# A change to a kernel

A Trainium2 kernel in raw Bass. Each change is traced through the code before it is run; then its result is given, and at the end why.

## The inputs

From the reference program:

~~~python
D_MODEL = 1024
BATCH = 1
SEQ = 512
DEPTH = 2
CHUNK = 64
EPS = 1e-6
ATTN_HEADS = 8
ATTN_KV_HEADS = 2
HEAD_DIM = 64
WINDOW = 128
WINDOW_CHUNKS = WINDOW // CHUNK
ROPE_THETA = 10000.0
Q_WIDTH = ATTN_HEADS * HEAD_DIM
KV_WIDTH = ATTN_KV_HEADS * HEAD_DIM
POOL_WINDOWS = (2, 4, 8, 16)
POOL_GROUP = 128
POOL_WIDTH = len(POOL_WINDOWS) * POOL_GROUP
POOL_OUT_GROUP = D_MODEL // len(POOL_WINDOWS)
CONV_WIDTH = 512
CONV_KERNEL = 31
SC_WIDTH = 512
SC_KERNEL = 3
N_BRANCHES = 4
N_MOD = 9
D_FF = 2816
IN_WIDTH = Q_WIDTH + 2 * KV_WIDTH + POOL_WIDTH + 2 * CONV_WIDTH + 3 * SC_WIDTH
kernel_name = 'hybrid_chunk_causal_block'
_drawn_inputs = setup_inputs
def setup_inputs(seed: int = 0) -> dict:
    key = jax.random.key(seed)
    ks = list(jax.random.split(key, 40))
    nxt = iter(ks)
    def nrm(shape, scale):
        return jax.random.normal(next(nxt), shape, jnp.float32) * scale
    def gain(shape):
        return 1.0 + nrm(shape, 0.1)
    L = DEPTH
    x = nrm((BATCH, SEQ, D_MODEL), 1.0)
    c = nrm((BATCH, D_MODEL), 1.0)
    start = jax.random.randint(next(nxt), (BATCH, 1), 0, 1024, dtype=jnp.int32)
    positions = start + jnp.arange(SEQ, dtype=jnp.int32)[None, :]
    return {
        'x': x,
        'c': c,
        'positions': positions,
        'ada_w': nrm((L, D_MODEL, N_MOD * D_MODEL), 0.5 * D_MODEL ** -0.5),
        'ada_b': nrm((L, N_MOD * D_MODEL), 0.01),
        'ffn1_norm': gain((L, D_MODEL)),
        'ffn1_wi': nrm((L, D_MODEL, 2 * D_FF), D_MODEL ** -0.5),
        'ffn1_wo': nrm((L, D_FF, D_MODEL), D_FF ** -0.5),
        'mix_norm': gain((L, D_MODEL)),
        'w_in': nrm((L, D_MODEL, IN_WIDTH), D_MODEL ** -0.5),
        'w_gate': nrm((L, D_MODEL, N_BRANCHES * D_MODEL), D_MODEL ** -0.5),
        'b_gate': nrm((L, N_BRANCHES * D_MODEL), 0.01),
        'q_norm': gain((L, HEAD_DIM)),
        'k_norm': gain((L, HEAD_DIM)),
        'attn_sinks': nrm((L, ATTN_HEADS), 0.5),
        'attn_wo': nrm((L, Q_WIDTH, D_MODEL), Q_WIDTH ** -0.5),
        'pool_w': nrm((L, len(POOL_WINDOWS), POOL_GROUP, POOL_OUT_GROUP), POOL_GROUP ** -0.5),
        'pool_scale': gain((L, D_MODEL)),
        'conv_dw': nrm((L, CONV_KERNEL, CONV_WIDTH), CONV_KERNEL ** -0.5),
        'conv_db': nrm((L, CONV_WIDTH), 0.01),
        'conv_ln_g': gain((L, CONV_WIDTH)),
        'conv_ln_b': nrm((L, CONV_WIDTH), 0.01),
        'conv_wo': nrm((L, CONV_WIDTH, D_MODEL), CONV_WIDTH ** -0.5),
        'sc_w': nrm((L, SC_KERNEL, SC_WIDTH), SC_KERNEL ** -0.5),
        'sc_wo': nrm((L, SC_WIDTH, D_MODEL), SC_WIDTH ** -0.5),
        'w_o': nrm((L, D_MODEL, D_MODEL), D_MODEL ** -0.5),
        'ffn2_norm': gain((L, D_MODEL)),
        'ffn2_wi': nrm((L, D_MODEL, 2 * D_FF), D_MODEL ** -0.5),
        'ffn2_wo': nrm((L, D_FF, D_MODEL), D_FF ** -0.5),
    }
def setup_inputs(seed=0):
    import zlib
    import numpy as np
    out = dict(_drawn_inputs(seed))
    spreads = {}
    factors = {'ada_b': 3.196,
     'b_gate': 8.0,
     'q_norm': 8.0,
     'k_norm': 8.0,
     'attn_sinks': 8.0,
     'pool_scale': 2.7,
     'conv_db': 8.0,
     'conv_ln_g': 3.631,
     'conv_ln_b': 27.383,
     'ffn2_norm': 2.834}
    for name, (base, spread) in spreads.items():
        noise = np.random.default_rng([zlib.crc32(name.encode()), seed]).standard_normal(out[name].shape)
        drawn = base * np.exp(spread * noise) if base else spread * noise
        out[name] = __import__('jax').numpy.asarray(drawn.astype(out[name].dtype))
    for name, factor in factors.items():
        out[name] = (out[name] * factor).astype(out[name].dtype)
    return out
~~~

## The kernel

This version passes the check below. Parts that the changes do not touch are left out, as marked.

~~~python
from contextlib import ExitStack
import numpy as np
import concourse.bass as bass
from concourse import mybir
F32 = mybir.dt.float32
F32R = mybir.dt.float32r
I32 = mybir.dt.int32
ACT = mybir.ActivationFunctionType
ALU = mybir.AluOpType
AX = mybir.AxisListType
ENG = mybir.EngineType
P = 128
LAYERS = 2
T = 512
D = 1024
DK = D // P
FFN = 2816
FK = FFN // P
UNITS = FK // 2
EPS = 1e-6
HD = 64
CHUNK = 64
NCH = T // CHUNK
QT = 4
TAPS = 31
SC_TAPS = 3
# ... lines 27 to 32 stand in the diff
PROJ_TILES = 30
C_POOL = C_PROJ + PROJ_TILES
C_SC = C_POOL + 10
C_CONV = C_SC + 16
C_ATTN = C_CONV + 16
C_WO = C_ATTN + 16
C_FFN2 = C_WO + DK
C_FFN2_OUT = C_FFN2 + 2 * FK
CHUNKS = C_FFN2_OUT + FK
SLOTS = 4
assert CHUNKS % SLOTS == 0 and C_PROJ % SLOTS == 2 and C_SC % SLOTS == 2
# ... lines 44 to 50 stand in the diff
_at = 0
for _name, _n in (("gain", 3 * DK), ("b_gate", 4 * DK), ("pool_scale", DK), ("conv_w", 4 * TAPS), ("conv_b", 4),
# ... lines 53 to 85 left out
for _name, _times, _banks in USES:
# ... lines 87 to 92 stand in the diff
        return 4 if (c - C_POOL) % 5 == 4 else 8
    return 4 if C_SC <= c < C_WO and (c - C_SC) % 2 else 8
N_HALF = sum(tiles_of(c) == 4 for c in range(CHUNKS))
N_FULL = CHUNKS - N_HALF
class Signal:
    def __init__(self, nc, ctx, name, per_layer=0, start=0):
        self.sem = ctx.enter_context(nc.semaphore(name))
# ... lines 100 to 102 left out
class Bank(Signal):
# ... lines 104 to 106 left out
    def before(self, l, phase, time=0):
        return self(l, time + FIRST_USE[phase, self.b])
    def after(self, l, phase, time=0):
        return self(l, time + (FIRST_USE[phase, self.b] + 1))
def trunk_program(nc, io):
    ctx = ExitStack()
    with ctx:
# ... lines 114 to 122 left out
        h_hi = sb("h_hi", [P, DK, T], F32R)
        h_lo = sb("h_lo", [P, DK, T], F32R)
        tmp = [sb(f"tmp{i}", [P, T]) for i in range(4)]
        mats = sb("mats", [P, 4, P])
        ones, head_ones, half_turn, ident = (mats[:, i, :] for i in range(4))
# ... lines 128 to 131 left out
        eps = sb("eps", [P, 1])
        table_load = sb("table_load", [P, 1])
        mod_gain = sb("mod_gain", [P, DK])
        mod_shift = sb("mod_shift", [P, DK])
        mod_gate = sb("mod_gate", [P, DK])
# ... lines 137 to 174 left out
        ps = [ctx.enter_context(nc.psum_tensor(f"bank{b}", [P, T], F32)) for b in range(8)]
        def sig(name, per_layer=0, start=0):
            return Signal(nc, ctx, name, per_layer, start)
        loaded = [sig(f"loaded{s}", 16 * (CHUNKS // SLOTS)) for s in range(SLOTS)]
        hi_done = sig("hi_done", CHUNKS)
        split = sig("split", CHUNKS, SLOTS)
        used = sig("used", CHUNKS, SLOTS)
        bank = [Bank(nc, ctx, b) for b in range(8)]
# ... lines 183 to 192 left out
        out_stored = sig("out_stored")
# ... lines 194 to 199 left out
        ada_sum = sig("ada_sum", HALVES)
# ... lines 201 to 218 stand in the diff
        sc_out_ready = sig("sc_out_ready", 4)
# ... lines 220 to 259 left out
        def loop(engine, first, last):
            return nc.Fori(first, last, engines=(engine,), hint_back_edge=True)
        def tile(flat, i):
            return flat[:, bass.ds(i * T, T)]
        def mod_cols(l, which):
            return mods[:, bass.ds(l * (MODS * DK) + which * DK, DK)]
# ... lines 266 to 269 left out
        def _(sp):
# ... lines 271 to 279 left out
            def load(l, c, slot, full=None, half=None):
# ... lines 281 to 283 left out
                else:
                    sp.dma_start(raw[slot][:, 0:4, :], io["half"][l * N_HALF + half]).then_inc(loaded[slot].sem, 16)
            with loop(ENG.SP, 0, LAYERS) as l:
                for c in range(SLOTS):
                    load(l, c, c, c)
                sp.dma_start(par[:], io["par"][l]).then_inc(par_loaded.sem, 16)
                with loop(ENG.SP, 0, ADA_STEP) as u:
                    for j in range(SLOTS):
                        load(l, u * 4 + (SLOTS + j), j, u * 4 + (SLOTS + j))
                        for b in range(2):
                            piece = u * 8 + (2 * j + b)
                            sp.wait_ge(ada_free.sem, ada_free(l, piece - 1))
                            sp.dma_start(ada_buf[b][:], io["ada_rest"][l * (HALVES * PIECES) + piece]
                                         ).then_inc(ada_loaded[b].sem, 16)
# ... lines 298 to 304 stand in the diff
                    for j in range(SLOTS):
# ... lines 306 to 320 left out
                full += (C_WO - C_SC) // 2
                rest = CHUNKS - C_WO
                with loop(ENG.SP, 0, rest // SLOTS) as u:
                    for j in range(SLOTS):
# ... lines 325 to 343 stand in the diff
                                        whi[slot][:, 0:tiles, :].bitcast(F32), ALU.subtract).then_inc(split.sem, 1)
            with loop(ENG.Pool, 0, LAYERS) as l:
                with loop(ENG.Pool, 0, C_POOL // SLOTS) as u:
# ... lines 347 to 360 left out
        def _(act):
            def hi(l, c, slot, tiles=8):
                act.wait_ge(loaded[slot].sem, loaded[slot](l, (c - slot) * 4 + 16))
# ... lines 364 to 383 stand in the diff
                        c = c0 + 2 * p
                        hi(l, u * 4 + (c + 4), c % SLOTS)
                        nc.scalar.activation(tmp[p][:], ps[2 * p][:], ACT.Silu).then_inc(bank[2 * p].sem, 1)
                        hi(l, u * 4 + (c + 5), (c + 1) % SLOTS)
# ... lines 388 to 397 stand in the diff
                            for j in range(SLOTS):
# ... lines 399 to 411 stand in the diff
                act.wait_ge(cond_ready.sem, 1)
                act.wait_ge(ada_first_loaded[4 * g].sem, 16)
                nc.scalar.activation(ada_total[g][:], ada_now[g][:, 0, :], ACT.Copy,
                                     scale=cond[:, 0:1]).then_inc(ada_first_begun.sem, 1)
# ... lines 416 to 419 left out
            for i in range(2):
                act.wait_ge(angle_sin.sem, i + 1)
# ... lines 422 to 438 stand in the diff
                def sc_high(i):
                    act.wait_ge(sc_out_ready.sem, sc_out_ready(l, i + 1))
                    nc.scalar.activation(sc_hi[:, i, :], sc_out[:], ACT.Copy).then_inc(sc_hi_ready.sem, 1)
                for i in range(4):
# ... lines 443 to 446 left out
                    nc.scalar.activation(tmp[0][:], ps[b][:], ACT.Sigmoid).then_inc(bank[b].sem, 1)
                    step(j + 2)
                    b = (j + 2) % 4
                    nc.scalar.activation(tmp[1][:], ps[b][:], ACT.Copy).then_inc(bank[b].sem, 1)
# ... lines 451 to 456 left out
                def qk_root(n):
# ... lines 458 to 461 left out
                    nc.scalar.activation(tmp[2][:], ps[b][:], ACT.Sqrt, bias=eps[:, 0:1],
                                         scale=1.0 / HD).then_inc(bank[b].sem, 1)
# ... lines 464 to 519 left out
                def pair_step(l, p, name, c0, which, scores=False, split_merged=False, last=False):
                    if scores:
                        nc.scalar.activation(q_now[:], tile(q, p), ACT.Copy).then_inc(q_now_ready.sem, 1)
                    for e in range(2):
# ... lines 524 to 530 left out
                        if scores and e == 0:
                            act.wait_ge(neg_max.sem, neg_max(l, p + 1))
                            for ch in range(NCH):
                                b = 4 + ch // 4
                                first = CHUNK if ch == 0 else 0
                                ins = nc.scalar.activation(
                                    probs[:, ch, first:], ps[b][:, (ch % 4) * P + first:(ch % 4 + 1) * P], ACT.Exp,
                                    bias=soft[:, 1, ch:ch + 1], scale=HD ** -0.5, accum_out=soft[:, 2, ch:ch + 1])
                                if ch % 4 == 3:
                                    ins.then_inc(bank[b].sem, 1)
                            nc.scalar.activation(soft[:, 3, :], soft[:, 1, :], ACT.Exp,
                                                 bias=par_col("sink", p)).then_inc(exp_ready.sem, 1)
# ... lines 543 to 559 left out
                with loop(ENG.Activation, 0, 4) as p:
                    pair_step(l, p, "conv", C_CONV, 2)
                with loop(ENG.Activation, 0, 3) as p:
# ... lines 563 to 571 stand in the diff
            links = [0]
            def link(ins):
                links[0] += 1
# ... lines 575 to 580 stand in the diff
            a, turns = angle[0], angle[1]
            link(V.tensor_copy(a[:], angle_i[:]))
            link(V.tensor_scalar(a[:], a[:], glob[:, G_FREQ:G_FREQ + 1], None, ALU.mult))
            for unit in (4096.0, 1.0):
# ... lines 585 to 591 left out
            V.tensor_scalar(a[:], a[:], -1.0, TWO_PI / 4, ALU.mult, ALU.add).then_inc(angles_ready.sem, 1)
            for g in range(ADA_FIRST):
                for k in range(1, DK):
# ... lines 595 to 597 left out
                    link(V.scalar_tensor_tensor(ada_total[g][:], ada_now[g][:, k, :], cond[:, k:k + 1],
                                                ada_total[g][:], ALU.mult, ALU.add))
                V.sem_inc(ada_first_summed.sem, 1)
            dve.wait_ge(ada_first_ready.sem, 1)
            n = ADA_FIRST * DK
# ... lines 603 to 627 stand in the diff
                    dve.wait_ge(bank[2 * p].sem, bank[2 * p].after(l, f"ffn{f}", u))
                    V.tensor_tensor(tmp[2 + p][:], tmp[p][:], ps[2 * p + 1][:],
                                    ALU.mult).then_inc(bank[2 * p + 1].sem, 1)
                def low(u, p):
                    n = u * 2 + p
                    dve.wait_ge(act_hi_ready.sem, act_hi_ready(l, n + (f * FK + 1)))
                    V.tensor_tensor(tile(act_lo, n), tmp[2 + p][:], tile(act_hi, n).bitcast(F32),
                                    ALU.subtract).then_inc(act_ready.sem, 1)
# ... lines 636 to 655 left out
                def unit(u, store, more):
                    for p in range(2):
                        product(u, p)
                        if store[p]:
                            store_mods(u * 2 + (p - 1))
                        if more[p]:
                            ada(u * 2 + p)
                        low(u, p)
                if f == 0:
                    unit(0, (False, True), (True, True))
                    with loop(ENG.DVE, 1, ADA_STEP) as u:
                        unit(u, (True, True), (True, True))
                    unit(ADA_STEP, (True, False), (False, False))
                    unit(ADA_STEP + 1, (False, False), (False, False))
# ... lines 670 to 701 stand in the diff
                V.tensor_scalar(neg_sink[:], par[:, PAR["sink"]:PAR["sink"] + QT], -1.0, None,
                                ALU.mult).then_inc(pads_ready.sem, 1)
                dve.wait_ge(pads_ready.sem, pads_ready(l, 1))
                def proj_bank(j):
                    phase = ("proj", j // 4) if j < 28 else ("proj_tail", 0)
                    return j % 4, phase
                def read_by_scalar(j):
                    b, (phase, time) = proj_bank(j)
                    dve.wait_ge(bank[b].sem, bank[b].after(l, phase, time))
# ... lines 711 to 879 left out
                for b in range(4):
                    dve.wait_ge(o_hi_ready.sem, o_hi_ready(l, b + 1))
                    tokens = slice(P * b, P * b + P)
                    V.tensor_tensor(o_lo[:, :, tokens].rearrange("p i (c t) -> p c i t", c=2),
                                    ps[4 + b][:].rearrange("p (c i t) -> p c i t", c=2, i=QT),
                                    o_hi[:, :, tokens].bitcast(F32).rearrange("p i (c t) -> p c i t", c=2),
                                    ALU.subtract).then_inc(bank[4 + b].sem, 1)
# ... lines 887 to 889 left out
                with loop(ENG.DVE, 0, 4) as p:
                    for e in range(2):
                        merge(p, e, "attn", C_ATTN, 2 * DK)
# ... lines 893 to 902 stand in the diff
            for b in range(8):
                pe.sem_inc(bank[b].sem, 1)
            def product(out, slot, i, rhs_hi, rhs_lo, start, stop):
                nc.tensor.matmul(out, whi[slot][:, i, :], rhs_hi, start=start, stop=False)
                nc.tensor.matmul(out, whi[slot][:, i, :], rhs_lo, start=False, stop=False)
# ... lines 908 to 922 stand in the diff
                        pe.wait_ge(bank[2 * p + 1].sem, bank[2 * p + 1].before(l, f"ffn{f}", u))
                        pe.wait_ge(split.sem, split(l, u * 4 + (c + 2)))
# ... lines 925 to 932 stand in the diff
                                if k == DK - 1:
                                    mm.then_inc(used.sem, 1)
                def ada_sums(h):
                    pe.wait_ge(ada_free.sem, ada_free(l, (h + 1) * PIECES))
                    for m in range(4):
# ... lines 938 to 982 stand in the diff
                for m in range(DK):
                    col = g * DK + m
                    mm = nc.tensor.matmul(ps[7][:, col:col + 1], ada_total[g][:, P * m:P * m + P], ones[:, 0:1],
# ... lines 986 to 996 stand in the diff
                    pe.wait_ge(split.sem, split(l, c + 1))
# ... lines 998 to 1015 stand in the diff
                def head_norm(n):
                    b = NORM_BANK[n]
                    pe.wait_ge(bank[b].sem, bank[b].before(l, f"norm{n}"))
                    pe.wait_ge(qk_square.sem, qk_square(l, n + 1))
                    nc.tensor.matmul(ps[b][:], head_ones, tmp[n % 2][:], start=True, stop=True).then_inc(qk_norm.sem, 1)
                def turn(n):
                    b = ROPE_BANK[n]
                    pe.wait_ge(bank[b].sem, bank[b].before(l, f"rope{n}"))
# ... lines 1024 to 1026 left out
                def turn_v():
                    pe.wait_ge(bank[J_V % 4].sem, bank[J_V % 4].after(l, "proj", J_V // 4))
                    for b in (4, 5):
                        pe.wait_ge(bank[b].sem, bank[b].before(l, "v_turn"))
                    for ch in range(NCH):
                        mm = nc.tensor.transpose(ps[4 + ch // 4][:, (ch % 4) * P:(ch % 4 + 1) * P],
# ... lines 1033 to 1035 left out
                for j in range(J_K, PROJ_TILES):
                    phase, time = ("proj", j // 4) if j < 28 else ("proj_tail", 0)
# ... lines 1038 to 1115 left out
                for ch in range(NCH):
                    for g in range(2):
                        cols = (ch % 2) * QT * CHUNK
                        mm = nc.tensor.matmul(ps[4 + ch // 2][HD * g:HD * g + HD, cols:cols + QT * CHUNK],
# ... lines 1120 to 1122 left out
                mm.then_inc(pv_ready.sem, 1)
# ... lines 1124 to 1133 left out
                    pe.wait_ge(bank[b].sem, bank[b].after(l, "pv"))
# ... lines 1135 to 1141 stand in the diff
    f = {k: np.asarray(v) for k, v in inputs.items()}
# ... lines 1143 to 1151 left out
        for half in range(2):
            for c in range(FK // 2):
                yield out_chunk(wo, half, c)
    full, half, par = [], [], []
# ... lines 1156 to 1210 left out
def kernel(**inputs):
# ... lines 1212 to 1215 left out
    io = {name: nc.dram_tensor(name + "_in", a.shape, mybir.dt.from_np(a.dtype), kind="ExternalInput").ap()
          for name, a in arrays.items()}
    io["rope_scratch"] = nc.dram_tensor("rope_scratch", (P, 2, T), F32).ap()
# ... lines 1219 to 1222 left out
~~~

## The check

Each version is built for the chip and then run in the instruction-level simulator with its race detector on. The run must end, and the outputs must be finite and agree with the reference within bounds. A version can fail by a data race, a semaphore race, a deadlock, NaN or inf, wrong values, a read of memory that it has not written, or a refusal by the build. The simulator fills memory that was never written with NaN and refuses most reads of bytes that still belong to an earlier tile. The race detector takes semaphore waits and drains, with what follows from them, as order. Queue order serves between TensorE's matmuls and transposes, except in the row-tile case below; on another engine it does not order a compute instruction's write after an earlier compute instruction's read, whatever the distance. It also counts as data races, when nothing orders them, two engines on one PSUM bank and 32-partition quadrant, reads included; two matmuls from different row tiles of one tiling mode into one bank and quadrant; and two Pool instructions in which different Q7 cores both read or both write the same 16 partitions, the cores being counted from each operand's start partition. A wait on an engine's compute instruction covers its earlier compute instructions. Most reads of SBUF or PSUM bytes last written under another tensor's name are refused, padding included.

## Change 1, to the kernel above

~~~diff
--- before.py
+++ after.py
@@ -27,6 +27,14 @@
 WINDOWS = (2, 4, 8, 16)
 UPAD = 16
 MODS = 9
+TOKENS = {None: slice(0, T), 0: slice(0, T // 2), 1: slice(T // 2, T)}
+STEPS = [(m, None) for m in range(4)] + [(m, t) for t in range(2) for m in range(4, DK)]
+SUMS = [(m, t) for m, t in STEPS if 1 <= m <= 5]
+OUT_TILES = len(STEPS) - 2
+def through(steps, m, t):
+    return steps.index((m, t)) + 1
+def replaced(m, t):
+    return through(SUMS, max(1, m - 2), t if m >= 6 else None)
 C_FFN1 = 0
 C_FFN1_OUT = C_FFN1 + 2 * FK
 C_PROJ = C_FFN1_OUT + FK
@@ -44,7 +52,6 @@
 ADA_FIRST = 2
 ADA_STEP = 9
 ADA_GROUPS = ADA_FIRST + LAYERS * ADA_STEP
-SUMS = 5
 HALVES = 2 * ADA_STEP
 PIECES = 4
 PAR = {}
@@ -87,6 +94,7 @@
     for _b in _banks:
         FIRST_USE[_name, _b] = USES_OF[_b]
         USES_OF[_b] += _times
+TOTAL_BANK, RMS_BANK = ((3, 4), (3, 4), (4, 4)), ((2, 5), (2, 5), (5, 5))
 NORM_BANK, ROPE_BANK = (4, 5, 4, 5, 4), (6, 7, 6, 7, 6)
 def tiles_of(c):
     if C_POOL <= c < C_SC:
@@ -201,18 +209,19 @@
         mods_done = sig("mods_done", HALVES, 1)
         coef_ready = sig("coef_ready", 3)
         gate_coef = sig("gate_coef", 3)
-        square_ready = sig("square_ready", 3 * DK, DK)
-        square_summed = sig("square_summed", 3 * SUMS, SUMS)
-        norm_sum = sig("norm_sum", 3)
-        rms_ready = sig("rms_ready", 3)
-        inv_rms = sig("inv_rms", 3)
-        xn_ready = sig("xn_ready", 3 * DK)
-        h_hi_ready = sig("h_hi_ready", 3 * DK)
-        h_ready = sig("h_ready", 3 * DK)
+        square_ready = sig("square_ready", 3 * len(STEPS), len(STEPS))
+        square_summed = sig("square_summed", 3 * len(SUMS), len(SUMS))
+        norm_sum = sig("norm_sum", 3 * 2)
+        rms_ready = sig("rms_ready", 3 * 2)
+        inv_rms = sig("inv_rms", 3 * 2)
+        xn_ready = sig("xn_ready", 3 * 2 * DK)
+        h_hi_ready = sig("h_hi_ready", 3 * 2 * DK)
+        h_ready = sig("h_ready", 3 * 2 * DK)
         act_hi_ready = sig("act_hi_ready", 2 * FK)
         act_ready = sig("act_ready", 2 * FK)
-        out_tile = sig("out_tile", 3 * 6)
-        x_updated = sig("x_updated", 3 * DK)
+        out_tile = sig("out_tile", 3 * OUT_TILES)
+        x_updated = sig("x_updated", 3 * len(STEPS), len(STEPS))
+        x_begun = sig("x_begun", 2 * 4)
         pads_ready = sig("pads_ready", 1)
         conv_tap = sig("conv_tap", 4 * (TAPS + 1))
         sc_tap = sig("sc_tap", 4 * SC_TAPS)
@@ -298,7 +307,7 @@
                 with loop(ENG.SP, ADA_STEP + 1, 20) as u:
                     for j in range(SLOTS):
                         load(l, u * 4 + j, j, u * 4 + j)
-                sp.wait_ge(h_ready.sem, h_ready(l, DK + 1))
+                sp.wait_ge(h_ready.sem, h_ready(l, 3 * DK + 1))
                 sp.wait_ge(rope_stored.sem, 32)
                 sp.dma_start(rope_tab[:], io["rope_scratch"]).then_inc(rope_loaded.sem, 16)
                 with loop(ENG.SP, 20, C_POOL // SLOTS) as u:
@@ -325,19 +334,19 @@
                         load(l, u * 4 + (C_WO + j), (C_WO + j) % SLOTS, u * 4 + (full + j))
                 for j in range(rest // SLOTS * SLOTS, rest):
                     load(l, C_WO + j, (C_WO + j) % SLOTS, full + j)
-            for m in range(DK):
-                sp.wait_ge(x_updated.sem, x_updated(LAYERS - 1, 2 * DK + m + 1))
-                sp.dma_start(io["out"][:, m, :], x[:, m, :]).then_inc(out_stored.sem, 16)
-            sp.wait_ge(out_stored.sem, 16 * DK)
+            for m, t in STEPS:
+                sp.wait_ge(x_updated.sem, x_updated(LAYERS - 1, 2 * len(STEPS) + through(STEPS, m, t)))
+                sp.dma_start(io["out"][:, m, TOKENS[t]], x[:, m, TOKENS[t]]).then_inc(out_stored.sem, 16)
+            sp.wait_ge(out_stored.sem, 16 * len(STEPS))
         @block.gpsimd
         def _(pool):
             pool.sem_inc(split.sem, SLOTS)
-            for m in range(1, SUMS + 1):
-                pool.wait_ge(square_ready.sem, m + 1)
+            for m, t in SUMS:
+                pool.wait_ge(square_ready.sem, through(STEPS, m, t))
                 if m >= 2:
-                    pool.wait_ge(square_summed.sem, m - 1)
-                nc.gpsimd.tensor_tensor(tmp[2][:], tmp[0][:] if m == 1 else tmp[2][:], tmp[m % 2][:],
-                                        ALU.add).then_inc(square_summed.sem, 1)
+                    pool.wait_ge(square_summed.sem, through(SUMS, m, t) - 1)
+                nc.gpsimd.tensor_tensor(tmp[2][:, TOKENS[t]], tmp[0 if m == 1 else 2][:, TOKENS[t]],
+                                        tmp[m % 2][:, TOKENS[t]], ALU.add).then_inc(square_summed.sem, 1)
             def lo(l, c, slot, tiles=8):
                 pool.wait_ge(hi_done.sem, hi_done(l, c + 1))
                 nc.gpsimd.tensor_tensor(wlo[slot][:, 0:tiles, :], raw[slot][:, 0:tiles, :],
@@ -364,20 +373,41 @@
                 act.wait_ge(used.sem, used(l, c + (1 - SLOTS)))
                 nc.scalar.activation(whi[slot][:, 0:tiles, :], raw[slot][:, 0:tiles, :],
                                      ACT.Copy).then_inc(hi_done.sem, 1)
-            def norm(l, s):
-                act.wait_ge(norm_sum.sem, norm_sum(l, s + 1))
-                nc.scalar.activation(ps[5][:], ps[4][:], ACT.Sqrt, bias=eps[:, 0:1],
-                                     scale=1.0 / D).then_inc(rms_ready.sem, 1)
-                act.wait_ge(coef_ready.sem, coef_ready(l, s + 1))
-                for k in range(DK):
-                    n = s * DK + k
-                    act.wait_ge(xn_ready.sem, xn_ready(l, n + 1))
-                    if k >= 2:
-                        act.wait_ge(h_ready.sem, h_ready(l, n - 1))
-                    nc.scalar.activation(tmp[2 + k % 2][:], tmp[k % 2][:], ACT.Identity,
-                                         bias=mod_shift[:, k:k + 1], scale=mod_gain[:, k:k + 1])
-                    nc.scalar.activation(h_hi[:, k, :], tmp[k % 2][:], ACT.Identity, bias=mod_shift[:, k:k + 1],
-                                         scale=mod_gain[:, k:k + 1]).then_inc(h_hi_ready.sem, 1)
+            def squares(l, s, steps):
+                for m, t in steps:
+                    act.wait_ge(x_updated.sem, x_updated(l, s * len(STEPS) + through(STEPS, m, t)))
+                    if m >= 2:
+                        act.wait_ge(square_summed.sem, square_summed(l, s * len(SUMS) + replaced(m, t)))
+                    nc.scalar.activation(tmp[m % 2][:, TOKENS[t]], x[:, m, TOKENS[t]],
+                                         ACT.Square).then_inc(square_ready.sem, 1)
+            def norm(l, s, c0):
+                for t in range(2):
+                    tokens = TOKENS[t]
+                    if s > 0 and t == 0:
+                        squares(l, s - 1, STEPS[4:8])
+                    if t == 0:
+                        hi(l, c0, c0 % SLOTS)
+                    act.wait_ge(norm_sum.sem, norm_sum(l, 2 * s + t + 1))
+                    nc.scalar.activation(ps[RMS_BANK[s][t]][:, tokens], ps[TOTAL_BANK[s][t]][:, tokens], ACT.Sqrt,
+                                         bias=eps[:, 0:1], scale=1.0 / D).then_inc(rms_ready.sem, 1)
+                    if t == 0:
+                        hi(l, c0 + 1, (c0 + 1) % SLOTS)
+                        act.wait_ge(coef_ready.sem, coef_ready(l, s + 1))
+                    for k in range(DK):
+                        n = (2 * s + t) * DK + k
+                        act.wait_ge(xn_ready.sem, xn_ready(l, n + 1))
+                        if k >= 2:
+                            act.wait_ge(h_ready.sem, h_ready(l, n - 1))
+                        nc.scalar.activation(tmp[2 + k % 2][:, tokens], tmp[k % 2][:, tokens], ACT.Identity,
+                                             bias=mod_shift[:, k:k + 1], scale=mod_gain[:, k:k + 1])
+                        nc.scalar.activation(h_hi[:, k, tokens], tmp[k % 2][:, tokens], ACT.Identity,
+                                             bias=mod_shift[:, k:k + 1],
+                                             scale=mod_gain[:, k:k + 1]).then_inc(h_hi_ready.sem, 1)
+                        if t == 0 and k in (2, 5):
+                            c = c0 + 2 + k // 3
+                            hi(l, c, c % SLOTS)
+                        if s > 0 and t == 0 and k in (6, 7):
+                            squares(l, s - 1, STEPS[8:10] if k == 6 else STEPS[10:12])
             def ffn(l, f, c0):
                 with loop(ENG.Activation, 0, UNITS) as u:
                     for p in range(2):
@@ -388,10 +418,10 @@
                         act.wait_ge(bank[2 * p + 1].sem, bank[2 * p + 1].after(l, f"ffn{f}", u))
                         nc.scalar.activation(tile(act_hi, u * 2 + p), tmp[2 + p][:],
                                              ACT.Copy).then_inc(act_hi_ready.sem, 1)
-            def out_product(l, s, c0, n, last=False):
+            def out_product(l, s, c0, n):
                 for half in range(2):
                     c = c0 + half * n
-                    ahead = n - (SLOTS if last and half == 1 else 0)
+                    ahead = n - SLOTS * half
                     loops = ahead // SLOTS if ahead >= 2 * SLOTS else 0
                     if loops:
                         with loop(ENG.Activation, 0, loops) as u:
@@ -399,13 +429,9 @@
                                 hi(l, u * 4 + (c + 4 + j), (c + j) % SLOTS)
                     for j in range(loops * SLOTS, ahead):
                         hi(l, c + 4 + j, (c + j) % SLOTS)
-                    if half == 1:
-                        nc.scalar.activation(table_load[:], eps[:], ACT.Sqrt)
-                    for m in range(4 * half, 4 * half + 4):
-                        act.wait_ge(x_updated.sem, x_updated(l, s * DK + m + 1))
-                        if m >= 2:
-                            act.wait_ge(square_summed.sem, square_summed(l, s * SUMS + max(1, m - 2)))
-                        nc.scalar.activation(tmp[m % 2][:], x[:, m, :], ACT.Square).then_inc(square_ready.sem, 1)
+                    if half == 0:
+                        squares(l, s, STEPS[:4])
+                nc.scalar.activation(table_load[:], eps[:], ACT.Sqrt)
             act.wait_ge(glob_loaded.sem, 32)
             nc.scalar.activation(cond[:], glob[:, G_C:G_C + DK], ACT.Silu).then_inc(cond_ready.sem, 1)
             def begin_ada(g):
@@ -422,17 +448,16 @@
                 act.dma_start(io["rope_scratch"][:, i, :], angle[2 + i][:]).then_inc(rope_stored.sem, 16)
             begin_ada(1)
             act.wait_ge(x_loaded.sem, 32)
-            for m in range(DK):
+            for m, t in STEPS:
                 if m >= 2:
-                    act.wait_ge(square_summed.sem, max(1, m - 2))
-                nc.scalar.activation(tmp[m % 2][:], x[:, m, :], ACT.Square).then_inc(square_ready.sem, 1)
+                    act.wait_ge(square_summed.sem, replaced(m, t))
+                nc.scalar.activation(tmp[m % 2][:, TOKENS[t]], x[:, m, TOKENS[t]],
+                                     ACT.Square).then_inc(square_ready.sem, 1)
             with loop(ENG.Activation, 0, LAYERS) as l:
-                for c in range(SLOTS):
-                    hi(l, c, c)
-                norm(l, 0)
+                norm(l, 0, C_FFN1)
                 ffn(l, 0, C_FFN1)
                 out_product(l, 0, C_FFN1_OUT, UNITS)
-                norm(l, 1)
+                norm(l, 1, C_PROJ)
                 def step(j):
                     c = C_PROJ + j + SLOTS
                     hi(l, c, c % SLOTS, tiles_of(c))
@@ -563,9 +588,10 @@
                     pair_step(l, p, "attn", C_ATTN, 0, split_merged=True)
                 pair_step(l, 3, "attn", C_ATTN, 0, split_merged=True, last=True)
                 out_product(l, 1, C_WO, DK // 2)
-                norm(l, 2)
+                norm(l, 2, C_FFN2)
                 ffn(l, 1, C_FFN2)
-                out_product(l, 2, C_FFN2_OUT, UNITS, last=True)
+                out_product(l, 2, C_FFN2_OUT, UNITS)
+                squares(l, 2, STEPS[4:])
         @block.vector
         def _(dve):
             V = nc.vector
@@ -575,6 +601,7 @@
                 ins.then_inc(setup_step.sem, 1)
                 dve.wait_ge(setup_step.sem, links[0])
             dve.sem_inc(ada_free.sem, 2)
+            dve.sem_inc(x_updated.sem, len(STEPS))
             dve.sem_inc(merged_ready.sem, 1)
             link(V.memset(eps[:], EPS))
             dve.wait_ge(glob_loaded.sem, 32)
@@ -603,25 +630,74 @@
             V.tensor_tensor(mods[:, 0:n], ps[7][:, 0:n], glob[:, G_ADA_B:G_ADA_B + n],
                             ALU.add).then_inc(mods_done.sem, 1)
             dve.wait_ge(rope_stored.sem, 32)
-            def norm(l, s):
+            def add_square(l, s, m, t):
+                dve.wait_ge(square_ready.sem, square_ready(l, s * len(STEPS) + through(STEPS, m, t)))
+                if m >= 2:
+                    dve.wait_ge(square_summed.sem, square_summed(l, s * len(SUMS) + through(SUMS, m, t) - 1))
+                V.tensor_tensor(tmp[2][:, TOKENS[t]], tmp[0 if m == 1 else 2][:, TOKENS[t]],
+                                tmp[m % 2][:, TOKENS[t]], ALU.add).then_inc(square_summed.sem, 1)
+            def update(l, s, m, t):
+                b = m + 4 if m < 4 else m if s != 1 else m - 4
+                if s != 1 and m >= 4:
+                    dve.wait_ge(x_begun.sem, x_begun(l, s // 2 * 4 + m - 3))
+                V.scalar_tensor_tensor(x[:, m, TOKENS[t]], ps[b][:, TOKENS[t]], mod_gate[:, m:m + 1],
+                                       x[:, m, TOKENS[t]], ALU.mult, ALU.add).then_inc(x_updated.sem, 1)
+            def begin_update(l, s, c):
+                V.tensor_scalar(mod_gate[:], mod_cols(l, 3 * s + 2), 1.0 if s == 1 else 0.5, None,
+                                ALU.mult).then_inc(gate_coef.sem, 1)
+                dve.wait_ge(gate_coef.sem, gate_coef(l, s + 1))
+                for m in range(4):
+                    if m < 3:
+                        dve.wait_ge(out_tile.sem, out_tile(l, s * OUT_TILES + m + 1))
+                    else:
+                        dve.wait_ge(used.sem, used(l, c + 1))
+                    update(l, s, m, None)
+                    if m >= 2:
+                        add_square(l, s, m - 1, None)
+                add_square(l, s, 3, None)
+                if s != 1:
+                    dve.wait_ge(used.sem, used(l, c + 1 + UNITS - SLOTS))
+                    for m in range(4, DK):
+                        V.scalar_tensor_tensor(x[:, m, :], ps[m - 4][:], mod_gate[:, m:m + 1], x[:, m, :],
+                                               ALU.mult, ALU.add).then_inc(x_begun.sem, 1)
+            def end_update(l, s, t, c, tiles, adds):
+                for m in tiles:
+                    if (m, t) == STEPS[-1]:
+                        dve.wait_ge(used.sem, used(l, c + 1))
+                    else:
+                        dve.wait_ge(out_tile.sem, out_tile(l, s * OUT_TILES + through(STEPS, m, t) - 1))
+                    update(l, s, m, t)
+                for m in adds:
+                    add_square(l, s, m, t)
+            def norm(l, s, c=None):
                 dve.wait_ge(mods_done.sem, mods_done(l, HALVES if s else 0))
                 dve.wait_ge(par_loaded.sem, par_loaded(l, 16))
                 V.scalar_tensor_tensor(mod_gain[:], mod_cols(l, 3 * s + 1), 1.0,
                                        par[:, PAR["gain"] + s * DK:PAR["gain"] + s * DK + DK], ALU.add, ALU.mult)
                 V.tensor_copy(mod_shift[:], mod_cols(l, 3 * s)).then_inc(coef_ready.sem, 1)
-                dve.wait_ge(rms_ready.sem, rms_ready(l, s + 1))
-                V.reciprocal(ps[5][:], ps[5][:]).then_inc(inv_rms.sem, 1)
-                dve.wait_ge(inv_rms.sem, inv_rms(l, s + 1))
-                for k in range(DK + 1):
-                    n = s * DK + k
-                    if k < DK:
-                        if k >= 2:
-                            dve.wait_ge(h_hi_ready.sem, h_hi_ready(l, n - 1))
-                        V.tensor_tensor(tmp[k % 2][:], x[:, k, :], ps[5][:], ALU.mult).then_inc(xn_ready.sem, 1)
-                    if k >= 1:
-                        dve.wait_ge(h_hi_ready.sem, h_hi_ready(l, n))
-                        V.tensor_tensor(h_lo[:, k - 1, :], tmp[2 + (k - 1) % 2][:],
-                                        h_hi[:, k - 1, :].bitcast(F32), ALU.subtract).then_inc(h_ready.sem, 1)
+                for t in range(2):
+                    tokens = TOKENS[t]
+                    if s > 0 and t == 0:
+                        end_update(l, s - 1, t, c, range(4, DK), (4, 5))
+                    dve.wait_ge(rms_ready.sem, rms_ready(l, 2 * s + t + 1))
+                    inv = ps[RMS_BANK[s][t]][:, tokens]
+                    V.reciprocal(inv, inv).then_inc(inv_rms.sem, 1)
+                    dve.wait_ge(inv_rms.sem, inv_rms(l, 2 * s + t + 1))
+                    for k in range(DK + 1):
+                        if s > 0 and t == 0 and k in (4, 6):
+                            end_update(l, s - 1, 1, c, (k, k + 1), ())
+                        n = (2 * s + t) * DK + k
+                        if k < DK:
+                            if k >= 2:
+                                dve.wait_ge(h_hi_ready.sem, h_hi_ready(l, n - 1))
+                            V.tensor_tensor(tmp[k % 2][:, tokens], x[:, k, tokens], inv,
+                                            ALU.mult).then_inc(xn_ready.sem, 1)
+                        if k >= 1:
+                            dve.wait_ge(h_hi_ready.sem, h_hi_ready(l, n))
+                            V.tensor_tensor(h_lo[:, k - 1, tokens], tmp[2 + (k - 1) % 2][:, tokens],
+                                            h_hi[:, k - 1, tokens].bitcast(F32), ALU.subtract).then_inc(h_ready.sem, 1)
+                    if s > 0 and t == 0:
+                        end_update(l, s - 1, 1, c, (), (4, 5))
             def ffn(l, f, c0):
                 def product(u, p):
                     dve.wait_ge(used.sem, used(l, u * 4 + (c0 + 2 * p + 2)))
@@ -670,32 +746,11 @@
                 else:
                     with loop(ENG.DVE, 0, UNITS) as u:
                         unit(u, (False, False), (False, False))
-            def add_square(l, s, m):
-                dve.wait_ge(square_ready.sem, square_ready(l, s * DK + m + 1))
-                if m >= 2:
-                    dve.wait_ge(square_summed.sem, square_summed(l, s * SUMS + m - 1))
-                V.tensor_tensor(tmp[2][:], tmp[0][:] if m == 1 else tmp[2][:], tmp[m % 2][:],
-                                ALU.add).then_inc(square_summed.sem, 1)
-            def out_product(l, s, c0, n):
-                V.tensor_scalar(mod_gate[:], mod_cols(l, 3 * s + 2), 1.0 if s == 1 else 0.5, None,
-                                ALU.mult).then_inc(gate_coef.sem, 1)
-                dve.wait_ge(gate_coef.sem, gate_coef(l, s + 1))
-                for half in range(2):
-                    for i in range(4):
-                        m = 4 * half + i
-                        if i < 3:
-                            dve.wait_ge(out_tile.sem, out_tile(l, s * 6 + half * 3 + i + 1))
-                        else:
-                            dve.wait_ge(used.sem, used(l, c0 + (half + 1) * n))
-                        V.scalar_tensor_tensor(x[:, m, :], ps[4 * (1 - half) + i][:], mod_gate[:, m:m + 1],
-                                               x[:, m, :], ALU.mult, ALU.add).then_inc(x_updated.sem, 1)
-                        if 2 <= m <= SUMS + 1:
-                            add_square(l, s, m - 1)
             with loop(ENG.DVE, 0, LAYERS) as l:
                 norm(l, 0)
                 ffn(l, 0, C_FFN1)
-                out_product(l, 0, C_FFN1_OUT, UNITS)
-                norm(l, 1)
+                begin_update(l, 0, C_FFN1_OUT + UNITS - 1)
+                norm(l, 1, C_PROJ - 1)
                 for pad in [z[:, 0:TAPS - 1] for z in z_pad] + [s_pad[:, 0:SC_TAPS - 1], v_pad[:, 0:CHUNK]] \
                         + [probs[:, 0, 0:CHUNK]] + [u[:, 0:UPAD] for u in u_pad]:
                     V.memset(pad, 0.0)
@@ -893,10 +948,12 @@
                         dve.wait_ge(mixed_hi_ready.sem, mixed_hi_ready(l, p * 2 + (e + 1)))
                         V.tensor_tensor(tile(mixed_lo, p * 2 + e), tile(merged, p * 2 + e),
                                         tile(mixed_hi, p * 2 + e).bitcast(F32), ALU.subtract).then_inc(mixed_ready.sem, 1)
-                out_product(l, 1, C_WO, DK // 2)
-                norm(l, 2)
+                begin_update(l, 1, C_WO + DK // 2 - 1)
+                norm(l, 2, C_FFN2 - 1)
                 ffn(l, 1, C_FFN2)
-                out_product(l, 2, C_FFN2_OUT, UNITS)
+                begin_update(l, 2, C_FFN2_OUT + UNITS - 1)
+                for t in range(2):
+                    end_update(l, 2, t, CHUNKS - 1, range(4, DK), (4, 5))
         @block.tensor
         def _(pe):
             pe.sem_inc(used.sem, SLOTS)
@@ -908,15 +965,37 @@
                 return nc.tensor.matmul(out, wlo[slot][:, i, :], rhs_hi, start=False, stop=stop)
             def carry_waits():
                 pe.sem_inc(waits_carried.sem, 1)
-            def norm_total(l, s):
-                pe.wait_ge(square_summed.sem, square_summed(l, s * SUMS))
-                nc.tensor.matmul(ps[4][:], ones, tmp[2][:], start=True, stop=False)
-                pe.wait_ge(square_ready.sem, square_ready(l, s * DK - 1))
-                nc.tensor.matmul(ps[4][:], ones, tmp[0][:], start=False, stop=False)
-                pe.wait_ge(square_ready.sem, square_ready(l, s * DK))
-                nc.tensor.matmul(ps[4][:], ones, tmp[1][:], start=False, stop=True).then_inc(norm_sum.sem, 1)
+            def norm_total(l, s, t):
+                total = ps[TOTAL_BANK[s][t]][:, TOKENS[t]]
+                steps, sums = (s - 1) * len(STEPS), (s - 1) * len(SUMS)
+                pe.wait_ge(square_summed.sem, square_summed(l, sums + through(SUMS, 5, t)))
+                nc.tensor.matmul(total, ones, tmp[2][:, TOKENS[t]], start=True, stop=False)
+                pe.wait_ge(square_ready.sem, square_ready(l, steps + through(STEPS, 6, t)))
+                nc.tensor.matmul(total, ones, tmp[0][:, TOKENS[t]], start=False, stop=False)
+                pe.wait_ge(square_ready.sem, square_ready(l, steps + through(STEPS, 7, t)))
+                nc.tensor.matmul(total, ones, tmp[1][:, TOKENS[t]], start=False, stop=True).then_inc(norm_sum.sem, 1)
+            def first_four(l, s, c0, phase):
+                for t in range(2):
+                    tokens = TOKENS[t]
+                    for first in (0, 2):
+                        if t == 0:
+                            for j in (first, first + 1):
+                                pe.wait_ge(bank[j].sem, bank[j].before(l, phase))
+                            if s == 2:
+                                pe.wait_ge(x_updated.sem, x_updated(l, (s - 1) * len(STEPS) + through(STEPS, 5 + first, 1)))
+                            pe.wait_ge(split.sem, split(l, c0 + first + 2))
+                        for k in range(DK):
+                            if first == 0:
+                                pe.wait_ge(h_ready.sem, h_ready(l, (2 * s + t) * DK + k + 1))
+                            if t == 0 and (first, k) == (2, 3):
+                                norm_total(l, s, 1)
+                            for j in (first, first + 1):
+                                mm = product(ps[j][:, tokens], (c0 + j) % SLOTS, k, h_hi[:, k, tokens],
+                                             h_lo[:, k, tokens], k == 0, k == DK - 1)
+                                if t == 1 and k == DK - 1:
+                                    mm.then_inc(used.sem, 1)
             def ffn(l, f, s, c0):
-                def unit(u, first=False, sums=(False, False)):
+                def unit(u, sums=(False, False)):
                     for p in range(2):
                         c = c0 + 2 * p
                         pe.wait_ge(bank[2 * p].sem, bank[2 * p].before(l, f"ffn{f}", u))
@@ -925,8 +1004,6 @@
                         for k in range(DK):
                             if k == 2 and sums[p]:
                                 ada_sums(u * 2 + (p - 2))
-                            if first and p == 0:
-                                pe.wait_ge(h_ready.sem, h_ready(l, s * DK + k + 1))
                             for side in range(2):
                                 mm = product(ps[2 * p + side][:], (c + side) % SLOTS, k, h_hi[:, k, :], h_lo[:, k, :],
                                              k == 0, k == DK - 1)
@@ -938,45 +1015,62 @@
                         mm = nc.tensor.matmul(ps[7][:, m:m + 1], ada_acc[:, P * m:P * m + P], ones[:, 0:1],
                                               start=True, stop=True)
                     mm.then_inc(ada_sum.sem, 1)
+                first_four(l, s, c0, f"ffn{f}")
                 if f == 0:
-                    unit(0, True)
                     with loop(ENG.PE, 1, ADA_STEP + 1) as u:
                         unit(u, sums=(True, True))
                     unit(ADA_STEP + 1)
                 else:
-                    unit(0, True)
                     with loop(ENG.PE, 1, UNITS) as u:
                         unit(u)
             def out_product(l, s, c0, n, ready, ready_at, rhs_hi, rhs_lo):
-                for half in range(2):
-                    banks = [4 * (1 - half) + i for i in range(4)]
-                    for b in banks:
-                        pe.wait_ge(bank[b].sem, bank[b].before(l, f"out{s}"))
-                    def chunk(k, c, c_static, first=False, last=False):
+                whole = n - SLOTS
+                def chunk(k, c, c_static, banks, t=None, tiles=range(4), first=False, last=False, begun=False,
+                          total=False):
+                    if t != 1 and tiles[0] == 0:
                         pe.wait_ge(split.sem, split(l, c + 1))
-                        if half == 0:
-                            pe.wait_ge(ready.sem, ready(l, ready_at + k + 2))
-                        order = [(kk, i) for kk in range(2) for i in range(4)]
-                        if last:
-                            order = [(kk, i) for i in range(4) for kk in range(2)]
-                        for kk, i in order:
-                            mm = product(ps[banks[i]][:], c_static % SLOTS, 4 * kk + i, tile(rhs_hi, k + kk),
-                                         tile(rhs_lo, k + kk), first and kk == 0, last and kk == 1)
-                            if last and kk == 1 and i < 3:
-                                mm.then_inc(out_tile.sem, 1)
+                    order = [(kk, i) for i in tiles for kk in range(2)] if last or begun else \
+                        [(kk, i) for kk in range(2) for i in tiles]
+                    tokens = TOKENS[t]
+                    for kk, i in order:
+                        if total and (kk, i) == (1, 0):
+                            norm_total(l, s + 1, 0)
+                        if begun and kk == 0 and i % 2 == 0:
+                            pe.wait_ge(x_updated.sem, x_updated(l, s * len(STEPS) + through(STEPS, 5 + i, 0)))
+                        here = bass.ds((k + kk) * T + tokens.start, tokens.stop - tokens.start)
+                        mm = product(ps[banks + i][:, tokens], c_static % SLOTS, 4 * kk + i, rhs_hi[:, here],
+                                     rhs_lo[:, here], first and kk == 0, last and kk == 1)
+                        if last and kk == 1 and (i < 3 or t == 0) and (t, banks) != (None, 0):
+                            mm.then_inc(out_tile.sem, 1)
+                    if t != 0:
                         mm.then_inc(used.sem, 1)
-                    c = c0 + half * n
-                    chunk(0, c, c, first=True)
-                    loops = (n - 2) // SLOTS
-                    if loops > 1:
-                        with loop(ENG.PE, 0, loops) as u:
-                            for j in range(SLOTS):
-                                chunk(u * 8 + (2 + 2 * j), u * 4 + (c + 1 + j), c + 1 + j)
-                    else:
-                        loops = 0
-                    for j in range(1 + SLOTS * loops, n - 1):
-                        chunk(2 * j, c + j, c + j)
-                    chunk(2 * (n - 1), c + n - 1, c + n - 1, last=True)
+                for b in range(4, 8):
+                    pe.wait_ge(bank[b].sem, bank[b].before(l, f"out{s}"))
+                def first_tiles(k, c, c_static, first=False, last=False):
+                    pe.wait_ge(ready.sem, ready(l, ready_at + k + 2))
+                    chunk(k, c, c_static, 4, first=first, last=last)
+                first_tiles(0, c0, c0, first=True)
+                loops = (n - 2) // SLOTS if n > 2 * SLOTS else 0
+                if loops:
+                    with loop(ENG.PE, 0, loops) as u:
+                        for j in range(SLOTS):
+                            first_tiles(u * 8 + (2 + 2 * j), u * 4 + (c0 + 1 + j), c0 + 1 + j)
+                for j in range(1 + SLOTS * loops, n):
+                    first_tiles(2 * j, c0 + j, c0 + j, last=j == n - 1)
+                for b in range(4):
+                    pe.wait_ge(bank[b].sem, bank[b].before(l, f"out{s}"))
+                c = c0 + n
+                for j in range(whole):
+                    chunk(2 * j, c + j, c + j, 0, first=j == 0, last=j == whole - 1)
+                banks = 4 if whole else 0
+                if whole:
+                    pe.wait_ge(x_updated.sem, x_updated(l, s * len(STEPS) + through(STEPS, 3, None)))
+                for tiles in (range(0, 2), range(2, 4)):
+                    for j in range(whole, n):
+                        chunk(2 * j, c + j, c + j, banks, 0, tiles, first=j == whole, last=j == n - 1)
+                for j in range(whole, n):
+                    chunk(2 * j, c + j, c + j, banks, 1, first=j == whole, last=j == n - 1, begun=j == whole,
+                          total=s < 2 and j == whole + 1)
             pe.wait_ge(x_loaded.sem, 32)
             for g in range(ADA_FIRST):
                 pe.wait_ge(ada_first_summed.sem, g + 1)
@@ -986,11 +1080,10 @@
                                           start=True, stop=True)
             mm.then_inc(ada_first_ready.sem, 1)
             with loop(ENG.PE, 0, LAYERS) as l:
-                norm_total(l, 0)
+                norm_total(l, 0, 0)
                 ffn(l, 0, 0, C_FFN1)
                 pe.wait_ge(mods_done.sem, mods_done(l, HALVES))
                 out_product(l, 0, C_FFN1_OUT, UNITS, act_ready, 0, act_hi, act_lo)
-                norm_total(l, 1)
                 def proj(j, c, c_static, phase, time):
                     b, slot = j % 4, c_static % SLOTS
                     pe.wait_ge(bank[b].sem, bank[b].before(l, phase, time))
@@ -998,18 +1091,7 @@
                     for k in range(DK):
                         mm = product(ps[b][:], slot, k, h_hi[:, k, :], h_lo[:, k, :], k == 0, k == DK - 1)
                     mm.then_inc(used.sem, 1)
-                for j in range(2):
-                    pe.wait_ge(bank[j].sem, bank[j].before(l, "proj"))
-                pe.wait_ge(split.sem, split(l, C_PROJ + 2))
-                for k in range(DK):
-                    pe.wait_ge(h_ready.sem, h_ready(l, DK + k + 1))
-                    for j in range(2):
-                        mm = product(ps[j][:], (C_PROJ + j) % SLOTS, k, h_hi[:, k, :], h_lo[:, k, :],
-                                     k == 0, k == DK - 1)
-                        if k == DK - 1:
-                            mm.then_inc(used.sem, 1)
-                for j in range(2, 4):
-                    proj(j, C_PROJ + j, C_PROJ + j, "proj", 0)
+                first_four(l, 1, C_PROJ, "proj")
                 with loop(ENG.PE, 1, 5) as u:
                     for j in range(4):
                         proj(j, u * 4 + (C_PROJ + j), C_PROJ + j, "proj", u)
@@ -1135,7 +1217,6 @@
                 carry_waits()
                 branch("attn", C_ATTN, o_hi, o_lo)
                 out_product(l, 1, C_WO, DK // 2, mixed_ready, 0, mixed_hi, mixed_lo)
-                norm_total(l, 2)
                 ffn(l, 1, 2, C_FFN2)
                 out_product(l, 2, C_FFN2_OUT, UNITS, act_ready, FK, act_hi, act_lo)
 def _lay_out(inputs):
~~~

### Trace

1. Hunks in order.
 - Constants: `STEPS` has 12 entries: m 0-3 whole, then m 4-7 for t=0, then for t=1. `SUMS` has 7, and `OUT_TILES` is 10.
 - `TOTAL_BANK` and `RMS_BANK` choose banks for the norm.
 - Signal totals change. `x_updated` gains a start of 12 and `x_begun` is new.
 - SP: the rope wait becomes `h_ready(l, 3 * DK + 1)`, and the output leaves in 12 pieces.
 - Pool: the first sums go by `SUMS`.
 - ACT: `squares`, a `norm` in two token halves, the next four `hi` moved into `norm`, and `ahead = n - SLOTS * half`.
 - DVE: `begin_update`, `end_update` and a halved `norm`.
 - PE: `norm_total` per half, `first_four`, and an `out_product` whose last four chunks run twice.

2. Signal arithmetic. For layer 0 and s=0, `norm_total` waits for 7-7+5=5 sums and 12-12+7=7, then 8, squares. For t=1 the values are 7, 11 and 12. The first phase produces exactly 12 squares and 7 sums. `dve.sem_inc(x_updated.sem, len(STEPS))` supplies the new start. These agree.

3. `replaced`: (2,·) and (3,·) give 1, (4,t) gives 2, (5,t) gives 3, (6,0)/(7,0) give 4/5, and (6,1)/(7,1) give 6/7. Each is the sum that last read the half of `tmp[m % 2]` being overwritten. Pool at layer 0 waits for `through(SUMS, m, t) - 1`, so its read-modify-write of `tmp[2]` is ordered.

4. `out_tile` increments. The first tiles with last give i=0..2, so 3. The whole chunks give none, by `(t, banks) != (None, 0)`. t=0 gives 4 and t=1 gives 3, for a total of 10. DVE waits 1..3, then 4..7 for t=0 and 8..10 for t=1. It uses `used` for m=3 and for (7,1). Every chunk increments `used` once, because t=0 is skipped. No instruction receives two increments.

5. out0: n=11, whole=7. Tiles 4-7 accumulate seven chunks in banks 0-3 and stop. `begin_update` waits `used(l, c + 1 + UNITS - SLOTS)`, which is 11+7=18 chunks past C_FFN1_OUT. It adds the partial to x, and `x_begun` orders the second add. The remaining four chunks start again in banks 4-7 after `x_updated` reaches (3,None), so the first tiles have been read. Both parts are scaled by the same `mod_gate`, so the sum is unchanged.

6. Do token halves in one bank clash? The start for t=1 clears the bits of the whole bank, but half 0 is already complete. PE could also write half 1 while DVE reads half 0. With `begun`, i=0 waits for (5,0) and i=2 for (7,0), so both banks of each pair have been read. At t=1 last, tiles are finished i by i, so DVE reads bank 4 while PE is in bank 5 or later.

7. Could the four retained weight slots deadlock ACT? In half 1 `ahead` is 7: the last is `hi` of chunk c+10, which waits for use of c+6, a whole chunk. Then ACT squares (4..7,0). DVE updates all four, then adds 4 and 5, so square (6,0) gets its sum. `hi(l, c0)` needs only chunk j=whole of pass t=1, completed before `norm_total` at j=whole+1. `norm_sum` follows, then `hi` of c0+1 (chunk whole+1). Those at k=2 and k=5 need whole+2 and the last chunk, and PE needs nothing from ACT for them. No cycle.

8. Case s=1: n=4, whole=0, banks 0-3. ACT issues `hi` for the second four chunks in half 0, before `squares(:4)`. The last needs chunk c0+3, the end of the first tiles. PE's t=0 pass then has its splits.

9. Interleaving inside norm, t=0. DVE updates (4,1),(5,1) at k=4 and (6,1),(7,1) at k=6. ACT squares (4,1),(5,1) after `h_hi` of k=6. It squares (6,1),(7,1) after `h_hi` of k=7, where (6,1) waits for sum (4,1). DVE makes that sum after k=8, which needs only `h_hi` of k=7, incremented before the squares. It closes. The temporaries used are half 0 for xn and half 1 for squares and sum, which are disjoint.

10. DVE reads x it updated itself, without waiting on `x_updated`. For either half the path is `x_updated`, ACT square, PE total, ACT sqrt, then `rms_ready`, on which DVE waits. In t=0 tiles 4-7 were updated through (7,0) before that. Ordered. In-place `reciprocal` is followed by a wait on `inv_rms`.

11. Norm banks.
 - s=1, t=0: total 3, rms 2, while PE writes 4-7. `first_four` reaches banks 2 and 3 only after `h_ready` of t=0, k=7, past all reads of `inv`.
 - t=1: total 4, rms 5. Sum (5,1) follows updates (4,1) to (7,1), so banks 4-7 are free.
 - s=2: total 4, rms 5, both read in `begin_update`. Does ACT's t=1 sqrt into bank 5 meet DVE's reads of half 0? ACT waited for the eighth `xn_ready` first.
 - s=2 products into banks 0,1 wait for (5,1) and into 2,3 for (7,1). The skill's PSUM rule of guarding by bank × quadrant is met.
 - s=0: totals 3 and 4, with previous readers behind the squares.

12. `first_four`: t=0 for j 0,1, then 2,3, then t=1 in the same order. `norm_total(l, s, 1)` sits at first=2, k=3, in bank 4, outside open groups. For s=1 and s=2 its squares come from ACT at k=6,7 of t=0, and of `h_ready` PE has by then only required that of t=0. ACT then waits for `norm_sum` t=1. `hi` of c0+3 comes at k=5, before that split is needed. No cycle. `used` rises at t=1, k=7, one per j in chunk order.

13. SP wait 25 is t=1, k=0 of norm 1. By then PE is past out0. Chunks 66-69 are loaded before this wait (the loop covers up to 79), so it does not block. Whether `rope_tab` shares bytes is in left-out lines; the wait is no earlier relative to out0 than before.

14. Same-engine write after read. ACT's Silu into `tmp[0]` after norm depends on PE's `used`, hence `h_ready`, hence DVE's wait on `h_hi_ready`. `mod_gate` is rewritten after ACT has waited for (7,1) and DVE for an `rms_ready` that ACT raises after that wait.

15. Layer end: ACT `squares(l, 2, STEPS[4:])` pairs with DVE's two `end_update` calls: updates t=0, sums, updates t=1, sums. `hi(1, 0)` waits for the retained chunk CHUNKS-4. The output DMA for (m,t) waits for 24 plus its step. Shapes are [128, 256] or [128, 512]; matmul moves 256 or 512 columns, one bank.

16. Weighing: no fault remains in the printed lines. The riskiest access is PE writing half 1 of a bank whose half 0 DVE evicts, closed by the `begun` wait on `through(STEPS, 5 + i, 0)`. The left-out `USES` table and buffer layout leave some doubt. The forecast is that the version passes.

Verdict before the run: it passes the check (chance of passing: 84 in 100).

### Result

The version passed the check.

## Why change 1 passed

A near version deadlocked:

~~~text
DeadlockException: Deadlock detected!
simulate(): machine quiescent with 31 timeline(s) still parked — deadlock:
  core 0 I-2268: parked on SemWait { wait: SyncWait { sync_type: semaphore, id: 155, ant_name: Some("x_updated"), wait_mode: sem_ge_reg, wait_value: None, wait_reg: Some("Activation_tmp_2264") }, receive_overhead_ns: 4 }
  core 0 I-4722: parked on SemWait { wait: SyncWait { sync_type: semaphore, id: 154, ant_name: Some("out_tile"), wait_mode: sem_ge_reg, wait_value: None, wait_reg: Some("DVE_tmp_4719") }, receive_overhead_ns: 7 }
[cut]
~~~

From that version to this one:

~~~diff
--- before.py
+++ after.py
@@ -1041,5 +1041,5 @@
                         mm = product(ps[banks + i][:, tokens], c_static % SLOTS, 4 * kk + i, rhs_hi[:, here],
                                      rhs_lo[:, here], first and kk == 0, last and kk == 1)
-                        if last and kk == 1 and (i < 3 or t == 0) and c_static != c0 + n + whole - 1:
+                        if last and kk == 1 and (i < 3 or t == 0) and (t, banks) != (None, 0):
                             mm.then_inc(out_tile.sem, 1)
                     if t != 0:
~~~

The fragile place is the count of `out_tile`. DVE waits for ten values per `out_product`: three for the first tiles, four for t=0 and three for t=1. PE must raise it exactly that often, although the whole-chunk pass also ends with `last=True`. `(t, banks) != (None, 0)` silences only that pass. First tiles carry banks 4, and with n=4 the split passes carry t=0 or 1.

The near version silenced `c_static == c0 + n + whole - 1`. With n=11 and whole=7 that is c0+17, the last whole chunk, as intended. With n=4 and whole=0 it is c0+3, the last first-tiles chunk, so three increments of s=1 vanish.

By the code, in layer 0 the count stands at 10 after s=0, and the t=0 pass of s=1 lifts it only to 14. DVE's waits for 11 to 14 can pass on those, but (5,0) needs 15. PE cannot raise it, because its t=1 pass waits on `through(STEPS, 5 + i, 0)`, which is DVE's update of (5,0). The message shows DVE parked on `out_tile` and Activation on `x_updated`. That these are the s=1 waits is likely, since the rest is cut. The deciding rule comes from the code: increments per pass must equal the waits. The banks stay safe through the same `begun` wait.

On a chip. No chip run of this version is shown, and a pass in the simulator leaves that open.

The trace in hindsight. The forecast was right. Step 4 decided it: it counts 3 + 4 + 3 = 10 increments, names `(t, banks) != (None, 0)` as what silences the whole chunks, and matches DVE's waits 1..3, 4..7 and 8..10. Step 8 covers n=4, whole=0, but does not recount `out_tile` there; the near version broke exactly in that case. Step 13 on the bytes of `rope_tab` and step 16 on the `USES` table rested on left-out lines; the pass settles both for the simulator only.

To carry over. When a loop is split into passes that share one helper with a conditional increment, evaluate the condition for every call's sizes, the degenerate one (here `whole` = 0) included, and compare increments with waits for each.
